# A change to a kernel

A Trainium2 kernel in raw Bass. Each change is traced through the code before it is run; then its result is given, and at the end why.

## The inputs

From the reference program:

~~~python
D_MODEL = 1024
BATCH = 1
SEQ = 512
DEPTH = 2
N_A_LAYERS = DEPTH // 2
N_B_LAYERS = DEPTH - N_A_LAYERS
EXPAND = 2
D_A = EXPAND * D_MODEL
POOL_WINDOWS = (2, 4, 8, 16)
N_POOL_GROUPS = len(POOL_WINDOWS)
POOL_GW = D_A // N_POOL_GROUPS
ATTN_PAIRS = ((128, 1), (512, 4), (2048, 16))
N_GROUPS = len(ATTN_PAIRS)
N_HEADS = 16
HEAD_DIM = D_MODEL // N_HEADS
D_B = N_HEADS * HEAD_DIM
BLK = 128
DN_ALPHA = (2 * DEPTH) ** 0.25
DN_BETA = (8 * DEPTH) ** -0.25
LN_EPS = 1e-5
NEG_INF = -1e30
DEPTH_2 = 1
MIX_W = 1024
CONV_K = 3
CONV_GROUPS = 8
HEAD_DIM_2 = 64
N_KV = 4
HPG = N_HEADS // N_KV
KV_W = N_KV * HEAD_DIM_2
L_CMP = 32
STRIDE_CMP = 16
CMP_HIDDEN = 128
L_SEL = 64
N_SEL_BLOCKS = 16
WINDOW = 512
Q_BLOCK = 16
CHUNK = 128
GM_GROUPS = 8
GM_GW = MIX_W // GM_GROUPS
N_BRANCH = 3
EPS = 1e-6
NEG = -1e30
A_OFF = 0
A_COLS = 4 * MIX_W
B_OFF = A_OFF + A_COLS
B_COLS = 2 * MIX_W + 6 * KV_W + 3 * N_HEADS
C_OFF = B_OFF + B_COLS
C_COLS = 3 * MIX_W
G_OFF = C_OFF + C_COLS
def setup_inputs(seed=0):
    out = dict(first_inputs(seed))
    for name, value in second_inputs(seed + 1).items():
        if name != "x":
            out[name + "_2"] = value
    for name, value in third_inputs(seed + 2).items():
        if name != "x":
            out[name + "_3"] = value
    return out
def setup_inputs(seed=0):
    import zlib
    import numpy as np
    out = dict(_drawn_inputs(seed))
    spreads = {}
    factors = {'norm2_w_3': 3.184}
    for name, (base, spread) in spreads.items():
        noise = np.random.default_rng([zlib.crc32(name.encode()), seed]).standard_normal(out[name].shape)
        drawn = base * np.exp(spread * noise) if base else spread * noise
        out[name] = __import__('jax').numpy.asarray(drawn.astype(out[name].dtype))
    for name, factor in factors.items():
        out[name] = (out[name] * factor).astype(out[name].dtype)
    return out
~~~

## The kernel

This version passes the check below. Parts that the changes do not touch are left out, as marked.

~~~python
import math
import numpy as np
import concourse.bass as bass
from concourse import mybir
from contextlib import ExitStack
F32 = mybir.dt.float32
F32R = mybir.dt.float32r
ACT = mybir.ActivationFunctionType
ALU = mybir.AluOpType
AX = mybir.AxisListType
P = 128
S = 512
D = 1024
KT = D // P
# ... lines 15 to 61 left out
def hybrid_jobs():
# ... lines 63 to 71 left out
    early = early_gates()
    post = [(n, m) for n in ("g1", "br0", "br1", "gv", "u", "gz", "g2", "br2", "o")
            for m in range(KT) if (n, m) not in early]
# ... lines 75 to 97 left out
def build(nc, d, out_t):
# ... lines 99 to 101 left out
    with ctx:
# ... lines 103 to 135 left out
        psum = ctx.enter_context(nc.psum_tensor("psum", [P, 8, S], F32))
# ... lines 137 to 241 left out
        def tile_columns(pe, t, bank, hi, lo, k0=0, n_k=KT, lo_sem=None, kept=None, midway=None,
# ... lines 243 to 247 left out
            for k in ks:
                if lo_sem is not None:
                    pe.wait_ge(lo_sem, k0 + k + 1)
                if kept is not None and k == KT - 1:
# ... lines 252 to 254 left out
                if midway is not None and k == ks[0] + 1:
                    midway()
            if ks[-1] == KT - 1:
                last.then_inc(w_used, 1 if kept is None else 2)
# ... lines 259 to 285 left out
        def residual_norm(block, w0, per_out, a_hi, a_lo, a_sem, resid, z, h, h_hi, h_lo, sq0, scale_of,
                          bias_of, name, begun=0, square_next=None, before_finish=None):
            SUMMED = KT - 1 if square_next is None else KT - 2
# ... lines 289 to 295 left out
            centre_in, shift_in, shift_sq_in = sem(name + "centre"), sem(name + "shift"), sem(name + "shift_sq")
# ... lines 297 to 310 left out
            def _(pool):
# ... lines 312 to 316 left out
                if square_next is not None:
# ... lines 318 to 322 left out
            def _(pe):
# ... lines 324 to 332 left out
                            pe.wait_ge(a_sem, AHEAD)
                            tile_columns(pe, w0 + 1, out_bank(begun), a_hi, a_lo, ks=range(AHEAD))
                            pe.wait_ge(w_split, split_no[w0] + 1)
                            pe.wait_ge(a_sem, KT)
                        w_hi, w_lo = parts_of(w0)
                        bank_take(pe, m % 4)
                        three(psum[:, m % 4], w_hi[:, m], w_lo[:, m], a_hi[KT - 1], a_lo[KT - 1], True,
                              True).then_inc(rest_done if m < begun - 1 else w_used, 1)
                    elif begun:
                        tile_columns(pe, w0 + 1 + m - begun, out_bank(m), a_hi, a_lo, midway=midway,
                                     ks=range(AHEAD if m == begun else 0, KT))
                    else:
                        for part in range(per_out):
                            tile_columns(pe, w0 + m * per_out + part, m % 4, a_hi, a_lo, part * KT,
                                         per_out * KT, a_sem if m == 0 else None,
                                         midway=midway if part == 0 else None)
                bank_take(pe, 7)
                pe.wait_ge(late_in, 1)
                nc.tensor.matmul(psum[:, 7], mean_d, st[:, 1], start=True, stop=False)
                pe.wait_ge(centred, KT)
                nc.tensor.matmul(psum[:, 7], mean_d, z[:, KT - 1], start=False, stop=True).then_inc(shift_in, 1)
                bank_take(pe, 5)
                for k in range(SUMMED, KT - 1):
                    pe.wait_ge(squared, k + 1)
                    nc.tensor.matmul(psum[:, 5], mean_d, sq[k % 6], start=(k == SUMMED), stop=False)
                pe.wait_ge(sq_total, 1)
                nc.tensor.matmul(psum[:, 5], mean_d, sq_sum, start=(SUMMED == KT - 1), stop=False)
                pe.wait_ge(squared, KT)
                nc.tensor.matmul(psum[:, 5], mean_d, sq[(KT - 1) % 6], start=False, stop=True).then_inc(power_in, 1)
                stay_busy(pe, 6, 5 if square_next is None else 4)
            @block.vector
            def _(dve):
                def finish(m):
                    if before_finish is not None:
                        before_finish(dve, m)
                    if begun and m < begun - 1:
                        dve.wait_ge(rest_done, m + 1)
                    else:
                        dve.wait_ge(w_used, tiles_used(m))
                    if m < begun:
                        nc.vector.tensor_tensor(z[:, m], z[:, m], psum[:, m % 4], ALU.add).then_inc(bk_free[m % 4], 1)
                    else:
                        nc.vector.scalar_tensor_tensor(z[:, m], resid[:, m], ALPHA, psum[:, out_bank(m)],
                                                       ALU.mult, ALU.add).then_inc(bk_free[out_bank(m)], 1)
                def centre(k):
                    nc.vector.scalar_tensor_tensor(z[:, k], psum[:, 4], -KT / HELD, z[:, k], ALU.mult,
                                                   ALU.add).then_inc(centred, 1)
                def unshift(k):
                    nc.vector.tensor_tensor(z[:, k], z[:, k], psum[:, 7], ALU.subtract)
                def scale(k):
                    nc.vector.scalar_tensor_tensor(z[:, k], z[:, k], scale_of(k), psum[:, 5], ALU.mult,
                                                   ALU.mult).then_inc(scaled_k, 1)
                def low(k):
                    if h_lo is None:
                        return
                    dve.wait_ge(h_hi_in, k + 1)
                    nc.vector.scalar_tensor_tensor(h_lo[k], z[:, k], bias_of(k), h_hi[k].bitcast(F32),
                                                   ALU.add, ALU.subtract).then_inc(h_lo_in, 1)
                finish(0)
                for m in range(1, HELD):
                    finish(m)
                    dve.drain()
                    nc.vector.tensor_tensor(st[:, 1], st[:, 1] if m > 1 else z[:, 0], z[:, m], ALU.add)
                dve.drain().then_inc(held_in, 1)
                for m in range(HELD, KT - 2):
                    finish(m)
                dve.drain()
                dve.wait_ge(centre_in, 1)
                for k in range(KT - 2):
                    centre(k)
                finish(KT - 2)
                dve.drain()
                centre(KT - 2)
                nc.vector.tensor_tensor(st[:, 1], z[:, HELD], z[:, HELD + 1], ALU.add)
                nc.vector.scalar_tensor_tensor(z[:, KT - 1], psum[:, 4], -KT / (HELD * ALPHA), resid[:, KT - 1],
                                               ALU.mult, ALU.add).then_inc(bk_free[4], 1)
                dve.drain()
                nc.vector.tensor_tensor(st[:, 1], st[:, 1], z[:, KT - 2], ALU.add).then_inc(late_in, 1)
                dve.wait_ge(w_used, tiles_used(KT - 1))
                nc.vector.scalar_tensor_tensor(z[:, KT - 1], z[:, KT - 1], ALPHA, psum[:, (KT - 1) % 4],
                                               ALU.mult, ALU.add).then_inc(centred, 1)
# ... lines 414 to 425 stand in the diff
                dve.wait_ge(rooted_s, 1)
# ... lines 427 to 437 stand in the diff
                dve.sem_inc(bk_free[5], 1)
            @block.scalar
            def _(act):
                def shifted(k):
                    nc.scalar.activation(h[:, k], z[:, k], ACT.Identity, bias=bias_of(k)).then_inc(h_late_in, 1)
                nc.scalar.preload_act_table_set(LN_EXP)
                for k in range(KT):
                    act.wait_ge(centred, k + 1)
                    if k >= 6:
                        act.wait_ge(sq_added, k - 5)
                    nc.scalar.activation(sq[k % 6], z[:, k], ACT.Square).then_inc(squared, 1)
                act.wait_ge(shift_in, 1)
                nc.scalar.activation(shift_sq, psum[:, 7], ACT.Square).then_inc(shift_sq_in, 1)
                act.wait_ge(var_in, 1)
                nc.scalar.activation(st[:, 0], psum[:, 5], ACT.Ln, bias=ccol("eps_ln"))
                act.drain()
                nc.scalar.activation(psum[:, 5], st[:, 0], ACT.Exp, scale=-0.5).then_inc(rooted_s, 1)
                if square_next is None:
                    for k in range(KT):
                        act.wait_ge(scaled_k, k + 1)
                        nc.scalar.activation(h_hi[k], z[:, k], ACT.Identity, bias=bias_of(k)).then_inc(h_hi_in, 1)
                        nc.scalar.activation(h[:, k], z[:, k], ACT.Identity, bias=bias_of(k))
                else:
                    for k in range(KT):
                        act.wait_ge(scaled_k, k + 1)
                        square_next(act, k, z[:, k], bias_of(k))
                    last_shifts.append((h_in, h_late_in, shifted))
            return (h_hi_in, h_lo_in) if square_next is None else last_shifts[0]
        row_in_s, row_read = [], []
        def row_fetch(eng, j, s, at):
            if row_used[s]:
                eng.wait_ge(row_read[0], row_last[s])
            eng.dma_start(arena[:, at * S:at * S + 1024], d["mod_rows"][j]).then_inc(row_in_s[s], 16)
            row_used[s] += 1
            row_last[s] = j + 1
        def row_dot(dve, j, s, use, at, junk, i, vec):
            dve.wait_ge(row_in_s[s], 16 * use)
            return nc.vector.scalar_tensor_tensor(arena[:, junk * S:junk * S + 1024],
                                                  arena[:, at * S:at * S + 1024], 1.0, vec, ALU.mult, ALU.mult,
                                                  accum_out=mod3[:, j, i:i + 1] if j < ROWS_MOD else
                                                  mod2[:, j - ROWS_MOD:j - ROWS_MOD + 1])
        def first_block(block):
            x_in = tiles(0, KT)
            x_hi, x_lo = singles(8, 8), singles(16, 8)
            pl = tiles(40, 16)
            p_hi, p_lo = singles(24, 16), singles(40, 16)
            sg = tiles(60, 16)
            g_hi, g_lo = singles(8, 16), singles(60, 16)
            PADS = 16
            WID = PADS + S
            ubuf = [arena[:, 56 * S + b * WID:56 * S + (b + 1) * WID] for b in range(2)]
            sbuf = [arena[:, 56 * S + 2 * WID:56 * S + 3 * WID], arena[:, 76 * S:76 * S + WID]]
            NEAR = 2 * P
            dist0 = arena[:, 76 * S:76 * S + NEAR + 3]
            dist12 = arena[:, 76 * S + S + 4:76 * S + S + 260]
            ubuf_ones = arena[:, 40 * S:41 * S]
            x_got = [sem(f"x_got{k}") for k in range(KT)]
            con_got, par_got = sem("con_got"), sem("par_got")
            x_hi_in, x_lo_in = sem("x_hi_in"), sem("x_lo_in")
            u_in, u_free, pads = sem("u_in"), sem("u_free"), sem("pads")
            p_raw, p_hi_in, p_lo_in = sem("p_raw"), sem("p_hi_in"), sem("p_lo_in")
            grp_half, g_raw, g_hi_in, g_lo_in = sem("grp_half"), sem("g_raw"), sem("g_hi_in"), sem("g_lo_in")
            dist_in = sem("dist_in")
            C0, W0, V0, Q0 = 32, 40, 56, 80
            O0 = Q0 + 56 + KEPT_FIRST
            keeps = first_keeps()
            keep_hi = [as_r(74, 2)]
            keep_hi_in, keep_lo_in, kept_in = sem("f_keep_hi"), sem("f_keep_lo"), sem("f_kept")
            def keeps_to(f):
                return sum(k <= f for k in keeps)
            def q_at(p, i):
                return Q0 + 7 * p + i + (keeps_to(7 * (p - 1) + i) if p else 0)
            def keep_at(j):
                p, i = divmod(keeps[j], 7)
                return q_at(p + 1, i) - 1
            row_in_s.extend(sem(f"row_in{s}") for s in range(ROW_SLOTS))
            row_read.append(sem("row_read"))
            cb_in, cb_ready, cr_in, cr_ready = sem("cb_in"), sem("cb_ready"), sem("cr_in"), sem("cr_ready")
            cb = arena[:, 56 * S:60 * S]
            c3_row, c2_row = arena[:, 60 * S:62 * S], arena[:, 62 * S:64 * S]
# ... lines 518 to 877 left out
            def _(pe):
# ... lines 879 to 918 left out
                for n in range(NU):
# ... lines 920 to 929 left out
                    if filler(n) is not None:
# ... lines 931 to 1019 left out
            def _(act):
# ... lines 1021 to 1032 left out
                for n in range(NU):
# ... lines 1034 to 1049 left out
                    if filler(n) is not None:
# ... lines 1051 to 2642 left out
        def recurrent_tail(block, mod, a2, head_done, out_done, b_in, y_hi_in, sig_b0, outputs, mean_square, squares,
# ... lines 2644 to 2865 left out
            def _(dve):
# ... lines 2867 to 2934 left out
                def unshift(k):
                    nc.vector.tensor_tensor(cv[:, k], cv[:, k], psum[:, 6], ALU.subtract)
# ... lines 2937 to 2941 left out
                unshift(0)
                dve.wait_ge(power_in, 1)
                nc.vector.tensor_tensor(psum[:, 7], psum[:, 7], sq[:, 0], ALU.subtract).then_inc(var_in, 1)
                for k in (1, 2, 3):
                    unshift(k)
                dve.drain()
                dve.wait_ge(rooted_s, 1)
                for k in range(KT):
# ... lines 2950 to 2952 left out
                    if k + 4 < KT:
                        unshift(k + 4)
# ... lines 2955 to 3444 left out
~~~

## The check

Each version is built for the chip and then run in the instruction-level simulator with its race detector on. The run must end, and the outputs must be finite and agree with the reference within bounds. A version can fail by a data race, a semaphore race, a deadlock, NaN or inf, wrong values, a read of memory that it has not written, or a refusal by the build. The simulator fills memory that was never written with NaN and refuses most reads of bytes that still belong to an earlier tile.

## Change 1, to the kernel above

~~~diff
--- before.py
+++ after.py
@@ -414,12 +414,13 @@
                 dve.drain().then_inc(bk_free[(KT - 1) % 4], 1)
                 dve.wait_ge(squared, KT)
                 dve.wait_ge(shift_sq_in, 1)
-                early = 1 if square_next is None else 2
+                early = 1 if square_next is None else 3
                 for k in range(early):
                     unshift(k)
                 dve.wait_ge(power_in, 1)
                 nc.vector.tensor_tensor(psum[:, 5], psum[:, 5], shift_sq, ALU.subtract).then_inc(var_in, 1)
                 ahead = early + 2
+                held_back = 0 if square_next is None else 2
                 for k in range(early, ahead):
                     unshift(k)
                 dve.drain()
@@ -427,11 +428,11 @@
                 for k in range(KT):
                     if k == ahead:
                         dve.drain()
-                    if k == KT - ahead:
+                    if k == KT - ahead + held_back:
                         dve.drain().then_inc(bk_free[7], 1)
                     scale(k)
-                    if k + ahead < KT:
-                        unshift(k + ahead)
+                    if k >= held_back and k - held_back + ahead < KT:
+                        unshift(k - held_back + ahead)
                     if k >= 1:
                         low(k - 1)
                 low(KT - 1)
~~~

### Trace

1. Inventory.
   - Hunk 1, line one: `early` goes from 2 to 3 when `square_next` is given. It touches `z[:, k]` and PSUM bank 7, read by `unshift`.
   - Hunk 1, line two: new `held_back`, 0 without `square_next`, 2 with it. `ahead = early + 2` becomes 5 with it.
   - Hunk 2, line one: the `bk_free[7]` release moves to `k == KT - ahead + held_back`.
   - Hunk 2, line two: `unshift` in the loop starts at `k >= held_back`, on index `k - held_back + ahead`.

2. Branch `square_next is None`. `early` = 1, `ahead` = 3, `held_back` = 0. The release is at k == 5, and the loop `unshift` handles k + 3 for k = 0..4, giving 3..7. The drain at k = 3 precedes `scale(3)`, `scale(4)` and `scale(5)`, whose unshifts 3, 4, 5 were issued at k = 0, 1, 2. The drain at k = 5 covers 6 and 7. This is the old sequence exactly.

3. Other branch: is each column unshifted exactly once? `early` = 3 gives 0, 1, 2 before `power_in`. `range(3, 5)` gives 3, 4. In the loop, k = 0 and 1 do nothing. k = 2 gives 2 - 2 + 5 = 5, k = 3 gives 6, k = 4 gives 7, and k = 5 would give 8, which `< KT` rejects. The eight columns 0..7 appear once each, none out of bounds.

4. Is any `scale(k)` issued behind an undrained `unshift(k)`? The VectorE page of the Trainium skill says that program order alone does not protect a same-engine read after write, so drains matter. Unshifts 0..4 are followed by `dve.drain()` and then `dve.wait_ge(rooted_s, 1)`, so `scale(0)` to `scale(4)` are safe. At k = 5, `if k == ahead` drains after unshifts 5, 6 and 7 were issued (k = 2, 3, 4). `scale(5)`, `scale(6)` and `scale(7)` follow it. Every pair is separated by a drain.

5. Bank 7 release. `KT - ahead + held_back` = 8 - 5 + 2 = 5. The last reader on DVE of bank 7 is `unshift(7)`, issued in trip 4. The drain at the head of trip 5 carries `then_inc(bk_free[7], 1)`, so the increment fires after that read completes. It occurs exactly once, as before: the old values gave 8 - 4 = 4, after `unshift(7)` in trip 3. The count on `bk_free[7]` is unchanged, and ACT's read of bank 7 for `shift_sq` ended before `shift_sq_in`, which DVE waited on.

6. Could the later release stall someone DVE needs? Between old and new release stand trip 4's `scale(4)`, `unshift(7)` and `low(3)`. The first two have no wait. `low` returns if `h_lo is None`; otherwise it waits on `h_hi_in`. Whether a caller passes `h_lo` together with `square_next` is left out. PE in this block takes bank 7 only for the mean, and its later `stay_busy(pe, 6, ...)` names bank 6. DVE's remaining printed need, `rooted_s`, was met before the loop. No cycle appears in the printed lines.

7. The moved access: `unshift(2)` now runs before `power_in`. Does anybody still read the old `z[:, 2]`? ACT squares it into `sq`, and `dve.wait_ge(squared, KT)` orders all eight squares first. PE's direct `z` operand is `z[:, KT - 1]` in the mean matmul; `shift_in` precedes `shift_sq`, so bank 7 is complete. PE's power matmuls read `sq` and `sq_sum`, not `z`. The pool body is left out; its printed products are `sq_added` and `sq_total`, sums of squares. Column 2 has the same printed protection as columns 0 and 1.

8. Bank collision: can DVE read bank 7 while another engine touches it? The PSUM page of the Trainium skill makes two engines on one bank and quadrant an error. PE's writes end at `shift_in`, ACT's read ends at `shift_sq_in`, and the next PE claim must pass `bk_free[7]`. In-loop unshifts in trips 2..4 use bank 7 while `scale` reads bank 5 on the same engine; ACT's Exp write to bank 5 completed by `rooted_s`. DVE does not collide with itself.

9. Consumers of `z`: `square_next(act, k, z[:, k], bias_of(k))` waits `scaled_k >= k + 1`. Scales still run in order 0..7, and no `unshift(j)` comes after `scale(j)`. ACT reads column k only, while DVE alters columns 5..7 at k = 2..4. Arithmetic per column is identical, so values do not move.

10. Weighing. The riskiest new access is `unshift(2)` ahead of `power_in`, closed by `dve.wait_ge(squared, KT)` and `dve.wait_ge(shift_sq_in, 1)`. Next is the drain placement, closed by `k == ahead` and the release both falling at 5. The forecast is a clean run.

Verdict before the run: it passes the check (chance of passing: 95 in 100).

### Result

The version passed the check. It also gave the right result on a Trainium2 chip.

## Why change 1 passed

A near version failed with a data race:

~~~text
PsumBankConflict: PSUM bank conflict (core 0): Activation READ(psum) and the earlier DVE READ(psum) both use PSUM bank 7, partitions 0-31, and nothing orders them: the earlier instruction is DVE instruction #195 and engine Activation is only synchronized with DVE instructions through #194.
Prior Instruction I-2847 : DVE TensorTensor wait:S[l1_shift]>=1 out=[dt.float32@arena_set+12288:[[43008, 128], [1, 512]]] in=[dt.float32@arena_set+12288:[[43008, 128], [1, 512]], dt.float32@psum_set+3584:[[4096, 128], [1, 512]]] op=AluOpType.subtract 
[cut]
~~~

From that version to this one:

~~~diff
--- before.py
+++ after.py
@@ -414,9 +414,8 @@
                 dve.drain().then_inc(bk_free[(KT - 1) % 4], 1)
                 dve.wait_ge(squared, KT)
-                dve.wait_ge(shift_in, 1)
-                early = 1 if square_next is None else 4
+                dve.wait_ge(shift_sq_in, 1)
+                early = 1 if square_next is None else 3
                 for k in range(early):
                     unshift(k)
-                dve.wait_ge(shift_sq_in, 1)
                 dve.wait_ge(power_in, 1)
                 nc.vector.tensor_tensor(psum[:, 5], psum[:, 5], shift_sq, ALU.subtract).then_inc(var_in, 1)
~~~

The easiest place to break was PSUM bank 7, which two engines read: ACT in `nc.scalar.activation(shift_sq, psum[:, 7], ACT.Square)` and DVE in every `unshift(k)`. The change issues a third `unshift` before the `power_in` wait. It holds because `dve.wait_ge(shift_sq_in, 1)` stands before the `for k in range(early)` loop, and the Square itself carries `.then_inc(shift_sq_in, 1)`, so ACT's read has completed before DVE's first.

The near version waited there only for `shift_in`, put the early unshifts next (`early` is 1 without `square_next`, 4 with it), and waited for `shift_sq_in` afterwards. Its message names exactly that pair: an ACT READ and a DVE READ of bank 7 with nothing ordering them, the DVE TensorTensor subtract carrying `wait:S[l1_shift]>=1`. `shift_in` orders both readers after PE's matmul but not against each other. The deciding rule, that two reads of one bank by different engines conflict, comes from the message and also from the PSUM page of the Trainium skill.

The loop edits hold too: with `ahead` = 5 and `held_back` = 2, columns 5, 6, 7 are unshifted at k = 2, 3, 4. The drain at k = 5 precedes `scale(5)` and carries the `bk_free[7]` release after the last bank 7 read.

The trace in hindsight. The forecast was right. Step 8 decided it: ACT's read ends at `shift_sq_in`, PE's writes at `shift_in`; step 5 had already noted that DVE waits for it. Step 10 ranks the drains and names the same wait, though it puts the risk in `unshift(2)` going ahead of `power_in` rather than in the two readers of bank 7.

Recounted: five unshifts precede the loop, trips 2, 3, 4 add 5, 6, 7, and the release falls at 5; without `square_next` the release is at 5 and the values are 1, 3, 0. 

Steps 6 and 7 rested on left-out lines (the callers' `h_lo`, the pool body). The pass settles both for the simulator, and the chip result was right as well.

To carry over. When an engine's first read of a PSUM bank is moved earlier, check that its wait covers, directly or through what the awaited engine had itself waited for, the completion of every other engine's earlier access to that bank, reads included, not only of the matmul that filled it.
